# A change to a kernel

A Trainium2 kernel in raw Bass. Each change is traced through the code before it is run; then its result is given, and at the end why.

## The inputs

From the reference program:

~~~python
D_MODEL = 1024
BATCH = 1
SEQ = 512
DEPTH = 1
N_MEM = 256
A_HEADS = 8
HEAD_DIM = 64
A_WIDTH = A_HEADS * HEAD_DIM
IDX_HEADS = 4
IDX_DIM = 64
TOPK_MAX = 256
Q_BLOCK = 128
B_GROUPS = 8
B_WIDTH = D_MODEL - A_WIDTH
CONV_B_WIDTH = 31
MIX_WIDTH = A_WIDTH + B_WIDTH
ROPE_THETA = 500000.0
ROT_DIM = HEAD_DIM // 4
CROSS_HEADS = 4
CROSS_HEAD_DIM = D_MODEL // CROSS_HEADS
D_FF = 2816
FFN_CONV_WIDTH = 3
EPS = 1e-6
IN_SPLITS = (A_WIDTH, HEAD_DIM, HEAD_DIM, IDX_HEADS * IDX_DIM, IDX_DIM, IDX_HEADS, 2 * B_WIDTH)
IN_COLS = sum(IN_SPLITS)
CHUNK = 64
MIX_WIDTH_2 = D_MODEL
LRU_WIDTH = MIX_WIDTH_2 // 2
ATT_WIDTH = MIX_WIDTH_2 - LRU_WIDTH
LRU_BLOCKS = 8
LRU_BLOCK_W = LRU_WIDTH // LRU_BLOCKS
CONV_W = 4
LRU_C = 8.0
ATT_HEADS = 8
ATT_HEAD_DIM = ATT_WIDTH // ATT_HEADS
D_FF_2 = -(-8 * D_MODEL // (3 * 256)) * 256
IN_COLS_2 = 2 * LRU_WIDTH + 3 * ATT_WIDTH
_drawn_inputs = setup_inputs
def setup_inputs(seed=0):
    out = dict(first_inputs(seed))
    for name, value in second_inputs(seed + 1).items():
        if name != "x":
            out[name + "_2"] = value
    return out
def setup_inputs(seed=0):
    import zlib
    import numpy as np
    out = dict(_drawn_inputs(seed))
    spreads = {}
    factors = {'norm_mix_g': 2.844,
     'ln_b_g': 3.506,
     'ln_b_b': 3.075,
     'norm_cross_g': 8.0,
     'norm_mem_g': 8.0,
     'norm_ffn_g': 3.397,
     'ffn_conv_b': 4.715,
     'b_rg_2': 50.956,
     'b_ig_2': 27.656}
    for name, (base, spread) in spreads.items():
        noise = np.random.default_rng([zlib.crc32(name.encode()), seed]).standard_normal(out[name].shape)
        drawn = base * np.exp(spread * noise) if base else spread * noise
        out[name] = __import__('jax').numpy.asarray(drawn.astype(out[name].dtype))
    for name, factor in factors.items():
        out[name] = (out[name] * factor).astype(out[name].dtype)
    return out
~~~

## The kernel

This version passes the check below. Parts that the changes do not touch are left out, as marked.

~~~python
import numpy as np
import concourse.bass as bass
from concourse import mybir
# ... lines 4 to 9 stand in the diff
P = 128
T = 512
QB = T // P
D = 1024
KB = D // P
F = 2816
FB = F // P
FH = FB // 2
HALF = 64
A_HEADS = 8
IDX_HEADS = 4
# ... lines 21 to 32 left out
GEMMS = (("in", 16), ("kc", 8), ("vc", 8), ("out", 8), ("qc", 8), ("oc", 8), ("ffn", 2 * FB),
         ("down", 16), ("in2", 20), ("out2", 8), ("ffn2", 2 * FB), ("down2", 16))
CHUNK, TILE = {}, {}
_c = _t = 0
for _name, _n in GEMMS:
    CHUNK[_name], TILE[_name] = _c, _t
# ... lines 39 to 54 left out
        self.eng, self.sem, self.at = eng, sem, 0
# ... lines 56 to 60 left out
    def then(self, ins):
        self.step(ins)
        self.settle()
# ... lines 64 to 69 left out
def build(nc, w8, w11, xT, memT, mem, positions, params, blockdiag, out):
    ctx = ExitStack()
    with ctx:
        def sb(name, shape, dt=F32, where=ctx):
            return where.enter_context(nc.sbuf_tensor(name, shape, dt))
        def sem(name):
            return ctx.enter_context(nc.semaphore(name))
        sb("to_2048", [P, 224])
        weights_raw = sb("weights_raw", [P, 2, FH * P + P])
        weights_high = sb("weights_high", [P, 2, FH * P + P], F32R)
        weights_low = sb("weights_low", [P, 2, FH * P + P], F32R)
        residual = sb("residual", [P, KB, T])
        a_high = sb("a_high", [P, KB, T], F32R)
        a_low = sb("a_low", [P, KB, T], F32R)
        par = sb("par", [P, 336])
        small = sb("small", [P, 96])
        ident = sb("ident", [P, P])
        ones = sb("ones", [P, P])
        rotate = sb("rotate", [P, P])
# ... lines 89 to 95 stand in the diff
        def col(name, n=0, width=1):
            c = PCOL[name]
            return par[:, c + n:c + n + width]
        def dcol(name, n):
            return par[:, bass.ds(PCOL[name] + n, 1)]
        eps = small[:, 0:1]
        tok_sum = small[:, 1:7]
        tok_root = small[:, 7:13]
        tok_factor = small[:, 13:19]
# ... lines 105 to 119 left out
        vc = sb("vc", [P, MB, D], where=s12)
# ... lines 121 to 166 left out
        h_high = sb("h_high", [P, FB, T], F32R, s3)
        h_low = sb("h_low", [P, FB, T], F32R, s3)
        gated = sb("gated", [P, 528], where=s3)
        work = sb("work", [P, 2, T], where=s3)
        y_tok = sb("y_tok", [P, QB, D], where=s3)
# ... lines 172 to 191 left out
        acc = ctx.enter_context(nc.psum_tensor("acc", [P, 2, T], F32))
        aux = [ctx.enter_context(nc.psum_tensor(f"aux{i}", [P, T], F32)) for i in range(6)]
        chunk_landed = [sem("chunk_landed0"), sem("chunk_landed1")]
        weight_high = sem("weight_high")
        weight_low = sem("weight_low")
# ... lines 197 to 201 left out
        summed = sem("summed")
        sums_ready = sem("sums_ready")
        root_ready = sem("root_ready")
# ... lines 205 to 208 left out
        consts_ready = sem("consts_ready")
# ... lines 210 to 296 left out
        breaks = sem("breaks")
        taken = sem("taken")
        takenT = sem("takenT")
        takenT_ready = sem("takenT_ready")
        stick_heads = sem("stick_heads")
        att_out = sem("att_out")
# ... lines 303 to 311 stand in the diff
        SQ = {"out": 0, "wo": 8, "down": 16, "ylru": 32, "yatt": 36, "out2": 40, "down2": 48}
# ... lines 313 to 318 stand in the diff
        CONV = [(n, k) for n in (2, 3) for k in range(TAPS)] + [(1, k) for k in range(SHARED_TAPS, TAPS)]
        INDEX = [(qb, 2 * half + i) for half in range(2) for qb in range(1, QB) for i in range(2)]
        def adds_before(i):
            return sum(k > 0 for _, k in PRODUCTS[:i])
        FIRST_PLAN = [("tile", 0, 0, KB), ("tile", 1, 0, KB), ("tile", 2, 0, 4), ("sum",), ("key_turn", 0),
                      ("spread",), ("wi",), ("query_turn", 0), ("key", 0), ("query", 0), ("tile", 2, 4, KB),
# ... lines 325 to 328 left out
        FIRST_PLAN += [("causal",), ("glu_scale", 0)]
# ... lines 330 to 451 left out
        def _(sp):
            def load(m, s, src, cols):
                sp.wait_ge(weight_low, 2 * m + s - 1)
                sp.dma_start(weights_raw[:, s, 0:cols], src).then_inc(chunk_landed[s], 16)
            sp.dma_start(weights_raw[:, 0, 0:KB * P], w8[0]).then_inc(chunk_landed[0], 16)
            for k in range(KB):
                if k == 2:
                    sp.dma_start(weights_raw[:, 1, 0:KB * P], w8[1]).then_inc(chunk_landed[1], 16)
                sp.dma_start(residual[:, k], xT[:, k]).then_inc(x_in[k], 16)
# ... lines 461 to 467 left out
            with sp.Fori(0, 8) as m:
                for s in range(2):
                    load(m + CHUNK["down"] // 2, s,
                         w11[bass.ds(2 * m + s, 1)].rearrange("a p n -> (a p) n"), FH * P)
            with sp.Fori(CHUNK["in2"] // 2, CHUNK["down2"] // 2) as m:
                for s in range(2):
                    load(m, s, w8_chunk(2 * m + s - 16), KB * P)
            with sp.Fori(0, 8) as m:
                for s in range(2):
                    load(m + CHUNK["down2"] // 2, s,
                         w11[bass.ds(2 * m + s + 16, 1)].rearrange("a p n -> (a p) n"), FH * P)
            for tt in range(QB):
                sp.wait_ge(out_ready, tt + 1)
                sp.dma_start(out[tt * P:(tt + 1) * P, :], y_tok[:, tt]).then_inc(stored, 16)
            sp.wait_ge(stored, 16 * QB)
        @block.gpsimd
        def _(pool):
            made = [0]
            def then(ins):
                made[0] += 1
                ins.then_inc(consts_ready, 1)
                pool.wait_ge(consts_ready, made[0])
            g = nc.gpsimd
            then(g.memset(ident[:], 0.0))
            then(g.affine_select(out=ident[:], in_=ident[:], compare_op=ALU.not_equal, fill=1.0, base=0,
                                 pattern=[[-1, P]], channel_multiplier=1))
# ... lines 494 to 500 stand in the diff
                                 fill=-1.0, base=-8, pattern=[[-HALF, 2], [-1, 8]], channel_multiplier=1))
            then(g.affine_select(out=heads[:, :, 8:16], in_=heads[:, :, 8:16], compare_op=ALU.not_equal,
                                 fill=1.0, base=0, pattern=[[-HALF, 2], [-1, 8]], channel_multiplier=1))
            copies = twice[:].rearrange("p (a b) -> p a b", b=HALF)
            then(g.affine_select(out=copies, in_=copies, compare_op=ALU.not_equal, fill=1.0, base=0,
                                 pattern=[[0, 2], [-1, HALF]], channel_multiplier=1))
            both = rotate_twice[:].rearrange("p (a b) -> p a b", b=HALF)
            then(g.affine_select(out=both[:, :, 0:8], in_=both[:, :, 0:8], compare_op=ALU.not_equal,
                                 fill=-1.0, base=-8, pattern=[[0, 2], [-1, 8]], channel_multiplier=1))
            then(g.affine_select(out=both[:, :, 8:16], in_=both[:, :, 8:16], compare_op=ALU.not_equal,
                                 fill=1.0, base=0, pattern=[[0, 2], [-1, 8]], channel_multiplier=1))
# ... lines 512 to 517 stand in the diff
                g.tensor_tensor(weights_low[:, s, 0:cols], weights_raw[:, s, 0:cols],
                                weights_high[:, s, 0:cols].bitcast(F32), ALU.subtract
                                ).then_inc(weight_low, 1)
            def lows(first, end, cols):
                with pool.Fori(first // 2, end // 2) as m:
                    for s in range(2):
                        low(m, s, cols)
# ... lines 525 to 528 left out
            for what, *n in FIRST_PLAN:
# ... lines 530 to 532 left out
                elif what == "fill" and n[2] == KB:
# ... lines 534 to 536 left out
                elif what == "mem_scale":
                    for k in range(*n):
                        pool.wait_ge(memT_in, 16)
                        pool.wait_ge(params_in, 16)
                        g.tensor_scalar(mem_raw[:, k], mem_raw[:, k], col("g_mem", k), None, ALU.mult
# ... lines 542 to 547 left out
                elif what == "glu_scale":
                    b, s = j // 2, j % 2
                    pool.wait_ge(row_ready, 1)
                    pool.wait_ge(tile_out[s], TILE["in"] // 2 + 2 + b + 1)
# ... lines 552 to 557 left out
                elif what == "product" and PRODUCTS[j][1] > 0:
# ... lines 559 to 562 left out
                    g.tensor_tensor(conv[:, b], conv[:, b], product[:, j % 2], ALU.add
                                    ).then_inc(last_conv_steps, 1)
            for first, end, cols in ((CHUNK["out"] + 6, CHUNK["down"], KB * P),
                                     (CHUNK["down"], CHUNK["in2"], FH * P),
                                     (CHUNK["in2"], CHUNK["in2"] + 2, KB * P)):
                lows(first, end, cols)
            pool.wait_ge(chunk_done, CHUNK["in2"])
            for b in range(QB):
                g.memset(v2[:, b], 0.0).then_inc(v2_clear, 1)
                low(CHUNK["in2"] // 2 + 1 + b // 2, b % 2, KB * P)
# ... lines 573 to 579 stand in the diff
            own = Steps(act, act_steps)
            act.dma_start(par[:, 0:PCOLS], params).then_inc(params_in, 16)
            act.dma_start(sine[:].bitcast(I32), positions.partition_broadcast(P)).then_inc(positions_in, 16)
            def high(m, s, cols=KB * P):
                act.wait_ge(chunk_landed[s], 16 * (m + 1))
                act.wait_ge(chunk_done, 2 * m + s - 1)
                a.copy(weights_high[:, s, 0:cols], weights_raw[:, s, 0:cols]).then_inc(weight_high, 1)
            def high_next(m, s, cols=KB * P):
                high(m + 1, s, cols)
            def tile_done(m, s):
                act.wait_ge(chunk_done, 2 * m + s + 1)
            def first_high(s):
                act.wait_ge(chunk_landed[s], 16)
                a.copy(weights_high[:, s, 0:KB * P], weights_raw[:, s, 0:KB * P]).then_inc(weight_high, 1)
            def square_x(k):
                if k >= 4:
                    act.wait_ge(x_summed, max(k - 4, 1))
                a.activation(gate[:, k % 4], residual[:, k], ACT.Square).then_inc(x_squared, 1)
            act.wait_ge(consts_ready, 4)
            own.step(a.activation(tok_root[:, 5:6], eps, ACT.Sqrt))
            first_high(0)
            act.wait_ge(params_in, 16)
            for k in range(KB):
                act.wait_ge(x_in[k], 16)
                a.activation(a_high[:, k], residual[:, k], ACT.Copy, scale=col("g_mix", k)
# ... lines 605 to 611 left out
            def tile_ends(n):
# ... lines 613 to 620 left out
                if n < 4:
                    a.copy(dst, acc[:, n % 2]).then_inc(tile_out[n % 2], 1)
                    high_next(n // 2, n % 2)
                else:
                    high_next(n // 2, n % 2)
                    a.copy(dst, acc[:, n % 2]).then_inc(tile_out[n % 2], 1)
            def fill_ends(n):
                q = CHUNK["kc"] + n
                high_next(q // 2, q % 2)
                if n >= KB and n % 4 == 3:
                    act.wait_ge(chunk_done, q + 1)
                    act.wait_ge(mem_factor, 1)
                    for b in range(MB):
                        at_ = (n - KB) // 4 * T
                        a.activation(vc[:, b, at_:at_ + T], acc[:, b], ACT.Copy,
                                     scale=tok_factor[:, QB + b:QB + b + 1]).then_inc(tile_out[b], 1)
# ... lines 637 to 648 left out
            for what, *n in FIRST_PLAN:
# ... lines 650 to 666 left out
                elif what == "mem_high":
                    for k in range(*n):
                        act.wait_ge(mem_scaled, k + 1)
                        a.copy(m_high[:, k], mem_raw[:, k]).then_inc(mem_high, 1)
# ... lines 671 to 678 left out
                elif what == "index":
                    act.wait_ge(index_logits, j + 1)
                    w = (INDEX[j][0] + 1) * P
                    a.activation(aux[j % 4][:, 0:w], aux[j % 4][:, 0:w], ACT.Relu,
                                 scale=HALF ** -0.5 * IDX_HEADS ** -0.5).then_inc(rel_ready, 1)
# ... lines 684 to 688 left out
                elif what == "chosen":
                    act.wait_ge(angle_ready, 3)
                    a.activation(sp[:, 0:4], sp[:, 0:4], ACT.Exp, scale=-1.0).then_inc(softplus_exp, 1)
                elif what == "logits":
# ... lines 693 to 699 left out
                    a.activation(prob[:, j % 3, 0:w], masked[:, j % 2, 0:w], ACT.Exp, scale=-1.0,
                                 bias=least[:, j % 2:j % 2 + 1],
                                 accum_out=head_total[qb % 2][:, h:h + 1]).then_inc(prob_raw, 1)
                elif what == "prob":
# ... lines 704 to 707 left out
                    a.copy(probT[:, j % 2, 0:w], turn_bank(what, j)[:, 0:w]).then_inc(probT_ready, 1)
# ... lines 709 to 715 left out
                elif what == "heads":
# ... lines 717 to 719 left out
                    a.copy(att_inverse[:], turn_bank(what, j)[:]).then_inc(inverse_out, 1)
# ... lines 721 to 724 left out
                elif what == "mean":
                    for b in range(4):
                        act.wait_ge(centred, b + 1)
                        a.activation(gate[:, b], conv[:, b], ACT.Square).then_inc(centred_squared, 1)
# ... lines 729 to 732 left out
                elif what == "ln_spread":
                    for b in range(4):
                        act.wait_ge(ln_scaled, b + 1)
                        own.then(a.activation(conv[:, b], conv[:, b], ACT.Silu, scale=col("ln_g", b),
                                              bias=col("ln_b", b)))
                        a.copy(a_high[:, 4 + b], conv[:, b]).then_inc(b_high_ready, 1)
            def take_root(rt, bank, width):
                act.wait_ge(sums_ready, rt + 1)
                a.activation(tok_root[:, 0:QB], bank[:, 0:QB], ACT.Sqrt, scale=1.0 / width, bias=eps
                             ).then_inc(root_ready, 1)
            def residual_tile(m, s, n, sq, op, gain, dst):
                act.wait_ge(tile_out[s], m + 1)
                if sq is not None:
                    act.wait_ge(summed, sq + n)
                    a.activation(square[:], residual[:, bass.ds(n, 1)], ACT.Square
                                 ).then_inc(squared, 1)
                a.activation(dst[:, bass.ds(n, 1)], residual[:, bass.ds(n, 1)], ACT.Copy,
                             scale=dcol(gain, n)).then_inc(operand_high, 1)
# ... lines 751 to 755 left out
            def cross_step(step):
                if step < len(CROSS):
# ... lines 758 to 760 left out
                    a.activation(xprob[:, step % 3], xmasked[:, step % 2], ACT.Exp, scale=-1.0,
                                 bias=least[:, step % 2:step % 2 + 1],
# ... lines 763 to 773 left out
                if j >= 0 and j % QB == QB - 1:
                    h = CROSS[j][0]
                    for d in range(2):
                        act.wait_ge(x_heads_done, 2 * h + d + 1)
                        a.copy(o_high[:, 2 * h + d], aux[4 + d][:]).then_inc(operand_high, 1)
# ... lines 779 to 792 left out
            def ffn(name, dst, last_cols, rt, base_):
                def pair(m, n, first=False, cols=KB * P):
# ... lines 795 to 799 left out
                    else:
                        act.wait_ge(tile_out[0], TILE[name] // 2 + n + 1)
                    a.activation(work[:, 0], work[:, 0], ACT.Silu).then_inc(silu_ready, 1)
                    high_next(m, 1, cols)
                    act.wait_ge(hidden_ready, base_ + n + 1)
                    a.copy(dst[:, bass.ds(n, 1)], work[:, bass.ds(1, 1)]).then_inc(operand_high, 1)
                base = CHUNK[name] // 2
# ... lines 807 to 811 left out
            def down_tile(m, t, s, n, next_cols):
# ... lines 813 to 815 left out
                act.wait_ge(summed, SQ["down"] + 2 * n)
                a.activation(square[:], residual[:, bass.ds(n, 1)], ACT.Square).then_inc(squared, 1)
                a.activation(work[:, bass.ds(0, 1)], residual[:, bass.ds(n, 1)], ACT.Square,
                             scale=dcol("g_final", n)).then_inc(squared, 1)
                a.activation(a_high[:, bass.ds(n, 1)], residual[:, bass.ds(n, 1)], ACT.Copy,
                             scale=both_gains[:, bass.ds(n, 1)]).then_inc(operand_high, 1)
# ... lines 822 to 832 left out
            a.activation(tok_root[:, 0:QB], scaled_sum, ACT.Sqrt, scale=1.0 / D, bias=eps
                         ).then_inc(root_ready, 1)
# ... lines 835 to 838 left out
            def squares(src, n, before_, count, sem_):
                act.wait_ge(sem_, count)
                act.wait_ge(summed, before_)
                a.activation(square[:], src[:, n], ACT.Square).then_inc(squared, 1)
            def high_parts(src, block0):
                for n in range(4):
                    act.wait_ge(y_scaled, block0 + n + 1)
                    a.copy(y_high[:, block0 + n], src[:, n]).then_inc(operand_high, 1)
            def stick_step(step):
                if step % 8 == 3 and step > 3:
                    p = step // 8 - 1
                    act.wait_ge(stick_heads, 8 * (p + 1))
                    a.copy(q2[:, p], aux[4][:]).then_inc(att_out, 1)
                if step < len(STICK):
                    p, qb, sub = STICK[step]
# ... lines 854 to 857 left out
                    a.activation(take[:, step % 3, 0:w], aux[sub][:, 0:w], ACT.Sigmoid,
                                 scale=HALF ** -0.5).then_inc(breaks, 1)
                    if step >= 2:
                        act.wait_ge(taken, step - 1)
                    a.activation(stay[:, step % 2, 0:w], aux[sub][:, 0:w], ACT.Sigmoid,
                                 scale=-HALF ** -0.5).then_inc(breaks, 1)
                j = step - 2
                if 0 <= j < len(STICK):
# ... lines 866 to 869 left out
                    a.copy(takeT[:, j % 2, 0:w], aux[2 + j % 2][:, 0:w]).then_inc(takenT_ready, 1)
            for what, *n in REC_PLAN:
# ... lines 872 to 879 left out
                elif what == "gate":
# ... lines 881 to 884 left out
                    a.activation(gates[:, r], aux[2 + (2 * j + r) % 4][:], ACT.Sigmoid,
                                 bias=col(("b_rg", "b_ig")[r], j)).then_inc(lgates_ready, 1)
# ... lines 887 to 890 left out
                elif what == "turn":
# ... lines 892 to 894 left out
                    for sub in range(2):
                        a.copy(v2[:, :, 2 * j + sub, sub * HALF:(sub + 1) * HALF],
                               blocks[:, :, sub * HALF:(sub + 1) * HALF]).then_inc(v2_out, 1)
                elif what == "root":
                    act.wait_ge(tanh_ready, j + 1)
                    act.wait_ge(tanh_used, j + 1)
                    a.activation(body, body, ACT.Sqrt).then_inc(lroot_ready, 1)
                elif what == "square":
# ... lines 903 to 907 left out
                elif what == "lru_sum":
                    take_root(RT["ylru"], aux[5], 4 * P)
# ... lines 910 to 913 left out
                elif what == "att_sum":
                    take_root(RT["yatt"], aux[5], 4 * P)
                elif what == "att_scale":
                    high_parts(q2, 4)
            for n in range(KB):
                if n % 2:
                    q = CHUNK["out2"] + 4 + n // 2
                    high_next(q // 2, q % 2)
                residual_tile(TILE["out2"] // 2 + 4 + n // 2, n % 2, n, SQ["out2"], OP["out2"], "g_ffn2", a_high)
            ffn("ffn2", h_high, FH * P, RT["out2"], FB)
            def back(n):
# ... lines 925 to 937 stand in the diff
                if n >= 2:
                    act.wait_ge(outT_done, n - 1)
# ... lines 940 to 951 stand in the diff
            own = Steps(dve, dve_steps)
            own.step(v.memset(glu[:, :, 0:TAPS - 1], 0.0))
            own.step(v.memset(kiT[0:HALF, 1], 0.0))
            own.step(v.memset(kT[0:HALF, 1], 0.0))
            own.step(v.memset(v_pad[:, 0, :, HALF:P], 0.0))
# ... lines 957 to 959 left out
            def add_x(j):
# ... lines 961 to 963 left out
                other = square_sum[:] if j > 1 else gate[:, 0]
                v.tensor_tensor(square_sum[:], other, gate[:, j % 4], ALU.add).then_inc(x_summed, 1)
            dve.wait_ge(params_in, 16)
            for k in range(KB):
                dve.wait_ge(x_in[k], 16)
                dve.wait_ge(operand_high, OP["x"] + k + 1)
                v.scalar_tensor_tensor(a_low[:, k], residual[:, k], col("g_mix", k),
# ... lines 971 to 978 left out
            own.then(v.tensor_scalar(sine[:], cosine[:], col("freq"), None, ALU.mult))
# ... lines 980 to 992 left out
            def rope(t, plain, table, bank):
# ... lines 994 to 997 left out
                v.tensor_tensor(t, t, bank, ALU.add).then_inc(roped, 1)
# ... lines 999 to 1034 left out
            for what, *n in FIRST_PLAN:
                j = n[0] if n else 0
                if what == "sum":
                    dve.wait_ge(token_root, 1)
                    v.reciprocal(tok_factor[:, 0:QB], tok_root[:, 0:QB]).then_inc(x_factor, 1)
# ... lines 1040 to 1053 left out
                elif what == "v":
                    dve.wait_ge(v_done, 1)
                    blocks = aux[5][:].rearrange("p (b f) -> p b f", f=P)
                    for sub in range(2):
                        v.tensor_tensor(v_pad[:, sub, :, sub * HALF:(sub + 1) * HALF], blocks[:, :, HALF:P],
                                        by_token(tok_factor, HALF), ALU.mult).then_inc(v_out, 1)
# ... lines 1060 to 1095 left out
                elif what == "mem_root":
                    dve.wait_ge(mem_root, 1)
                    v.reciprocal(tok_factor[:, QB:QB + MB], tok_root[:, QB:QB + MB]).then_inc(mem_factor, 1)
# ... lines 1099 to 1106 left out
                elif what == "logits":
# ... lines 1108 to 1115 left out
                    v.tensor_tensor_reduce(out=masked[:, j % 2, 0:w], in0=aux[h % 2][:, 0:w], in1=mask,
                                           scale=-HALF ** -0.5, scalar=3e38, op0=ALU.add, op1=ALU.min,
# ... lines 1118 to 1121 left out
                elif what == "total":
# ... lines 1123 to 1125 left out
                    v.reciprocal(head_inverse, head_total[j % 2]).then_inc(inverse_ready, 1)
# ... lines 1127 to 1138 left out
                elif what == "mean":
                    dve.wait_ge(mean_ready, 1)
                    for b in range(4):
                        v.scalar_tensor_tensor(conv[:, b], aux[5][:], -1.0 / (4 * P), conv[:, b], ALU.mult,
                                               ALU.add).then_inc(centred, 1)
                elif what == "variance":
                    dve.wait_ge(ln_root, 1)
                    v.reciprocal(tok_factor[:, 0:QB], tok_root[:, 0:QB]).then_inc(ln_factor, 1)
# ... lines 1147 to 1162 left out
            def token_factor(rt):
                dve.wait_ge(root_ready, rt + 1)
                v.reciprocal(tok_factor[:, 0:QB], tok_root[:, 0:QB]).then_inc(factor_ready, 1)
# ... lines 1166 to 1174 left out
            def add_squares(count, total_, squares, to=None):
                dve.wait_ge(squared, count)
                v.tensor_tensor(total_ if to is None else to, total_, squares, ALU.add).then_inc(summed, 1)
# ... lines 1178 to 1181 left out
            def second_half(name, to, gain, dst_high, dst_low):
                own.then(v.memset(aux[5][:], 0.0))
                for n in range(KB):
# ... lines 1185 to 1191 left out
                    dve.wait_ge(summed, SQ[to] + n + 1)
# ... lines 1193 to 1231 left out
            def ffn(name, dst_high, dst_low, op, base, taps):
                def pair(i):
# ... lines 1234 to 1238 left out
                    if taps:
# ... lines 1240 to 1245 left out
                        v.scalar_tensor_tensor(work[:, 0], gated[:, 0:T], dcol("fconv_w", c), work[:, 0],
                                               ALU.mult, ALU.add).then_inc(gate_ready, 1)
                    dve.wait_ge(chunk_done, CHUNK[name] + 2 * i + 2)
                    v.tensor_tensor(work[:, 1], acc[:, 1], row_factor[:], ALU.mult).then_inc(tile_out[1], 1)
                    dve.wait_ge(tile_out[1], t + 1)
                    dve.wait_ge(silu_ready, base + i + 1)
                    v.tensor_tensor(work[:, 1], work[:, 1], work[:, 0], ALU.mult).then_inc(hidden_ready, 1)
                    dve.wait_ge(hidden_ready, base + i + 1)
# ... lines 1254 to 1276 left out
            def down(i):
                for s in range(2):
# ... lines 1279 to 1283 left out
                    dve.wait_ge(summed, SQ["down"] + 2 * n + 2)
            own.run(0, KB // 2, 0, down)
            dve.wait_ge(root_ready, RT["down"] + 1)
            v.reciprocal(first_factor, tok_root[:, 0:QB]).then_inc(factor_ready, 1)
            dve.wait_ge(factor_ready, RT["down"] + 1)
            dve.wait_ge(sums_ready, RT["down"] + 2)
            own.then(v.tensor_tensor(scaled_sum, aux[1][:, 0:QB], first_factor, ALU.mult))
            v.tensor_tensor(scaled_sum, scaled_sum, first_factor, ALU.mult).then_inc(rescaled, 1)
            dve.wait_ge(root_ready, RT["down"] + 2)
# ... lines 1293 to 1295 left out
            dve.wait_ge(factor_spread, RT["down"] + 2)
# ... lines 1297 to 1300 left out
            def out_of(n, dst):
                dve.wait_ge(chunk_done, CHUNK["in2"] + n + 1)
                v.tensor_tensor(dst, acc[:, n % 2], row_factor[:], ALU.mult).then_inc(tile_out[n % 2], 1)
                dve.wait_ge(tile_out[n % 2], TILE["in2"] // 2 + n // 2 + 1)
# ... lines 1305 to 1315 left out
            def stick_step(step):
                if step >= len(STICK):
                    return
                p, qb, sub = STICK[step]
# ... lines 1320 to 1324 left out
                back = stay[:, i, 0:w][:, ::-1]
# ... lines 1326 to 1328 left out
            for what, *n in REC_PLAN:
# ... lines 1330 to 1358 left out
                elif what == "before":
                    dve.wait_ge(tanh_ready, j + 1)
                    v.tensor_scalar(inverse_sum[:, j], body, 1.0, None, ALU.add).then_inc(tanh_used, 1)
# ... lines 1362 to 1384 left out
                elif what == "square":
                    at_ = squares_before(what, j) + 1
                    add_squares(at_, square_sum[:], square[:])
                    dve.wait_ge(summed, at_)
# ... lines 1389 to 1393 left out
                elif what == "lru_spread":
                    token_factor(RT["ylru"])
                elif what == "att_spread":
                    token_factor(RT["yatt"])
                elif what == "lru_scale":
                    scale_parts(RT["ylru"], lru_gate, "g_lru")
                elif what == "lru_low":
                    low_parts(lru_gate, OP["ylru"], 0)
                elif what == "att_square":
                    if j < 3:
                        at_ = squares_before(what, j) + 1
                        add_squares(at_, xc[:, 0], square[:])
                        dve.wait_ge(summed, at_)
                elif what == "att_scale":
                    dve.wait_ge(sums_ready, RT["yatt"] + 1)
                    v.memset(small[:, 95:96], 0.0).then_inc(summed, 1)
                    dve.wait_ge(factor_spread, RT["yatt"] + 1)
                    for n in range(5):
                        if n < 4:
                            v.scalar_tensor_tensor(q2[:, n], q2[:, n], col("g_att", n), aux[5][:], ALU.mult,
                                                   ALU.mult).then_inc(y_scaled, 1)
                        if n:
                            dve.wait_ge(operand_high, OP["yatt"] + n)
                            v.tensor_tensor(y_low[:, 3 + n], q2[:, n - 1], y_high[:, 3 + n].bitcast(F32),
                                            ALU.subtract).then_inc(operand_low, 1)
            second_half("out2", "out2", "g_ffn2", a_high, a_low)
# ... lines 1420 to 1435 stand in the diff
            A = (a_high, a_low)
            B = (b_high, b_low)
            M = (m_high, m_low)
            O = (o_high, o_low)
            Y = (y_high, y_low)
            H = (h_high, h_low)
            def chunk(m, s, blocks, bank, operand, k0=0, start=True, stop=True, ready=None, cols=T,
                      first=0, opens=0, closes=None):
                pe.wait_ge(weight_low, 2 * m + s + 1)
                high, low = operand
                closes = (FH if blocks == FH else KB) - 1 if closes is None else closes
                for k in range(first, blocks):
                    if ready is not None:
                        pe.wait_ge(operand_low, ready + k + 1)
                    wide = slice(k * P, (k + 1) * P)
                    passes = ((weights_high, high), (weights_high, low), (weights_low, high))
                    for n, (w, x_) in enumerate(passes):
                        last = t_.matmul(acc[:, bank, 0:cols], w[:, s, wide], x_[:, k0 + k, 0:cols],
# ... lines 1454 to 1457 left out
            def free(bank, t):
                pe.wait_ge(tile_out[bank], t)
            def gemm_pair(name, i, operand, cols=T):
                m, t = CHUNK[name] // 2 + i, TILE[name] // 2 + i
# ... lines 1462 to 1464 left out
            def gemm(name, pairs, operand, ready=None, sums=None, spreads=None, cols=T):
                m, t = CHUNK[name] // 2, TILE[name] // 2
                free(0, t)
                chunk(m, 0, KB, 0, operand, ready=ready, cols=cols)
                if sums:
                    sums()
                free(1, t)
                chunk(m, 1, SPREAD, 1, operand, cols=cols)
                if spreads:
                    spreads()
                chunk(m, 1, KB, 1, operand, cols=cols, first=SPREAD)
                if pairs > 1:
                    with pe.Fori(1, pairs) as i:
                        gemm_pair(name, i, operand, cols=cols)
            def sum_features(count, src, bank):
                pe.wait_ge(summed, count)
                for tt in range(QB):
                    last = t_.matmul(bank[:, tt:tt + 1], src[:, tt * P:(tt + 1) * P],
                                     ones[:, 0:1], start=True, stop=True)
                last.then_inc(sums_ready, 1)
            def spread(factor, bank):
                for tt in range(QB):
                    last = t_.transpose(bank[:, tt * P:(tt + 1) * P],
                                        factor[:, tt:tt + 1].broadcast_to([P, P]), ident[:])
                return last
            def spread_factor(rt, bank):
                pe.wait_ge(factor_ready, rt + 1)
                spread(tok_factor, bank).then_inc(factor_spread, 1)
# ... lines 1493 to 1499 stand in the diff
                    pe.wait_ge(weight_high, s + 1)
                    pe.wait_ge(operand_high, OP["x"] + k + 1)
                    t_.matmul(acc[:, s], weights_high[:, s, k * P:(k + 1) * P], a_high[:, k], start=k == 0,
                              stop=False)
                for k in range(KB):
                    pe.wait_ge(operand_low, OP["x"] + k + 1)
                    for s in range(2):
                        t_.matmul(acc[:, s], weights_high[:, s, k * P:(k + 1) * P], a_low[:, k], start=False,
                                  stop=False)
                for s in range(2):
                    pe.wait_ge(weight_low, s + 1)
                    for k in range(KB):
                        last = t_.matmul(acc[:, s], weights_low[:, s, k * P:(k + 1) * P], a_high[:, k],
                                         start=False, stop=k == KB - 1)
                    last.then_inc(chunk_done, 1)
            def in_tile(n, k, end):
                m, s = n // 2, n % 2
                if k == 0:
                    free(s, m)
                chunk(m, s, end, s, A, first=k)
            def blocks_of(src, bank):
                for b in range(QB):
                    last = t_.transpose(bank[:, b * P:(b + 1) * P], src[:, b * P:(b + 1) * P], ident[:])
                return last
            def memory(n, k, end):
# ... lines 1525 to 1536 left out
                pe.wait_ge(weight_low, q + 1)
                i = k // 4
                for b in range(MB):
                    rows, wide = slice(b * P, (b + 1) * P), slice(i * T, (i + 1) * T)
# ... lines 1541 to 1555 left out
            def half_tile(name, kind, c, t, k0, end, operand, block0, sem_, before_):
# ... lines 1557 to 1559 left out
                pe.wait_ge(weight_low, q + 1)
                high, low = operand
                for k in range(k0, end):
                    pe.wait_ge(sem_, before_(k))
                    wide = slice((4 * t + k) * P, (4 * t + k + 1) * P)
# ... lines 1565 to 1570 left out
            for what, *n in FIRST_PLAN:
# ... lines 1572 to 1583 left out
                elif what == "spread":
                    pe.wait_ge(x_factor, 1)
                    spread(tok_factor, aux[5]).then_inc(x_spread, 1)
# ... lines 1587 to 1672 left out
                elif what == "ln_spread":
                    pe.wait_ge(ln_factor, 1)
                    spread(tok_factor, aux[5]).then_inc(ln_spread, 1)
# ... lines 1676 to 1680 left out
            def cross_step(step):
                if step < len(CROSS):
                    h, qb = CROSS[step]
                    if qb == 0:
                        for s in range(2):
                            pe.wait_ge(tile_out[s], TILE["qc"] // 2 + h + 1)
# ... lines 1687 to 1740 left out
            def down(name, n, t, s, ready=None, between=None):
                m = CHUNK[name] // 2 + n
                free(s, t)
                for half in range(2):
                    chunk(m, half, FH, s, H, k0=half * FH, start=half == 0, stop=half == 1,
                          ready=None if ready is None else ready + half * FH)
                    if between and half == 0:
                        between()
            def down_gemm(name, ready, after=None):
                for s in range(2):
                    down(name, s, TILE[name] // 2, s, ready=ready if s == 0 else None)
                with pe.Fori(1, KB // 2) as i:
                    for s in range(2):
                        down(name, 2 * i + s, TILE[name] // 2 + i, s)
            down_gemm("down", OP["h"])
            def two_sums():
                sum_features(SQ["down"] + 2 * KB, square_sum[:], aux[0])
                sum_features(SQ["down"] + 2 * KB, work[:, 1], aux[1])
            def two_factors():
                pe.wait_ge(factor_ready, RT["down"] + 2)
                spread(first_factor, aux[1]).then_inc(factor_spread, 1)
                spread(tok_factor, aux[0]).then_inc(factor_spread, 1)
            gemm("in2", 1, A, OP["down"], sums=two_sums, spreads=two_factors)
            def in2_tile(n, k, end):
                m, s = CHUNK["in2"] // 2 + n // 2, n % 2
                if k == 0:
                    free(s, TILE["in2"] // 2 + n // 2)
                chunk(m, s, end, s, A, first=k)
            def out2_half(kind, c, t, k0, end):
# ... lines 1770 to 1775 stand in the diff
                    if step % 8 == 0:
                        pe.wait_ge(v2_out, 2 * (p + 1))
                        for n in (9 + 3 * p, 10 + 3 * p):
                            pe.wait_ge(tile_out[n % 2], TILE["in2"] // 2 + n // 2 + 1)
                    if step >= 2:
                        pe.wait_ge(breaks, 2 * (step - 1))
# ... lines 1782 to 1788 stand in the diff
                    pe.wait_ge(taken, j + 1)
                    if j >= 2:
                        pe.wait_ge(takenT_ready, j - 1)
                    for b in range(STICK[j][1] + 1):
                        last = t_.transpose(aux[2 + j % 2][:, b * P:(b + 1) * P],
                                            take[:, j % 3, b * P:(b + 1) * P], ident[:])
                    last.then_inc(takenT, 1)
                j = step - 3
                if 0 <= j < len(STICK):
                    p, qb, sub = STICK[j]
# ... lines 1799 to 1801 left out
                    for b in range(qb + 1):
                        last = t_.matmul(aux[4][:, qb * P:(qb + 1) * P], v2[:, b, 2 * p + sub],
                                         takeT[:, j % 2, b * P:(b + 1) * P],
                                         start=sub == 0 and b == 0, stop=sub == 1 and b == qb)
                    last.then_inc(stick_heads, 1)
            for what, *n in REC_PLAN:
# ... lines 1808 to 1810 left out
                elif what == "half":
# ... lines 1812 to 1819 left out
                elif what == "turn":
                    pe.wait_ge(tile_out[j % 2], TILE["in2"] // 2 + (8 + 3 * j) // 2 + 1)
# ... lines 1822 to 1836 left out
                elif what == "lru_spread":
                    spread_factor(RT["ylru"], aux[5])
                elif what == "att_spread":
                    spread_factor(RT["yatt"], aux[5])
                elif what == "att_sum":
                    pe.wait_ge(v2_out, 8)
                    pe.wait_ge(squared, squares_before("att_square", 3) + 1)
                    pe.wait_ge(summed, squares_before("att_square", 3))
                    for tt in range(QB):
                        span = slice(tt * P, (tt + 1) * P)
                        t_.matmul(aux[5][:, tt:tt + 1], xc[:, 0, span], ones[:, 0:1], start=True, stop=False)
                        last = t_.matmul(aux[5][:, tt:tt + 1], square[:, span], ones[:, 0:1], start=False,
# ... lines 1849 to 1856 left out
            gemm("ffn2", FB, A, OP["out2"],
                 sums=lambda: sum_features(SQ["out2"] + KB, square_sum[:], aux[0]),
                 spreads=lambda: spread_factor(RT["out2"], aux[0]))
            def turn_out(n):
                pe.wait_ge(out_scaled, n + 1)
                if n >= 2:
                    pe.wait_ge(outT_out, n - 1)
                for b in range(QB):
# ... lines 1865 to 1879 stand in the diff
    return cut.reshape(len(starts), rows, P, width).transpose(0, 2, 1, 3).reshape(len(starts), P, -1)
def _row_pairs(w):
    cut = w.reshape(4, 2, P, 2, T)
    return cut.transpose(3, 0, 2, 1, 4).reshape(8, P, -1)
def _columns(v):
# ... lines 1885 to 1906 left out
        both = np.stack([_column_blocks(gate, every), _column_blocks(up, every)], 1)
# ... lines 1908 to 1949 left out
~~~

## The check

Each version is built for the chip and then run in the instruction-level simulator with its race detector on. The run must end, and the outputs must be finite and agree with the reference within bounds. A version can fail by a data race, a semaphore race, a deadlock, NaN or inf, wrong values, a read of memory that it has not written, or a refusal by the build. The simulator fills memory that was never written with NaN and refuses most reads of bytes that still belong to an earlier tile.

## Change 1, to the kernel above

~~~diff
--- before.py
+++ after.py
@@ -4,6 +4,7 @@
 from contextlib import ExitStack
 F32 = mybir.dt.float32
 F32R = mybir.dt.float32r
+BF16 = mybir.dt.bfloat16
 I32 = mybir.dt.int32
 ALU = mybir.AluOpType
 ACT = mybir.ActivationFunctionType
@@ -89,7 +90,8 @@
         twice = sb("twice", [P, P])
         rotate_twice = sb("rotate_twice", [P, P])
         causal = sb("causal", [P, P])
-        strict = sb("strict", [P, P])
+        strict = sb("strict", [P, P], BF16)
+        ident16 = sb("ident16", [P, P], BF16)
         row_factor = sb("row_factor", [P, T])
         square = sb("square", [P, T])
         square_sum = sb("square_sum", [P, T])
@@ -303,9 +305,16 @@
         out_scaled = sem("out_scaled")
         outT_done = sem("outT_done")
         outT_out = sem("outT_out")
-        out_sums = sem("out_sums")
         out_ready = sem("out_ready")
         stored = sem("stored")
+        last_done = sem("last_done")
+        last_out = sem("last_out")
+        last_squared = sem("last_squared")
+        last_gained = sem("last_gained")
+        last_turned = sem("last_turned")
+        last_back = sem("last_back")
+        last_sums = sem("last_sums")
+        last_root = sem("last_root")
         OP = {"x": 0, "a": 8, "out": 12, "oc": 20, "wo": 28, "h": 36,
               "down": 58, "ylru": 66, "yatt": 70, "out2": 74, "h2": 82}
         HALVES = {"out": 0, "oc": 8, "out2": 16}
@@ -313,6 +322,7 @@
         RT = {"out": 0, "wo": 1, "down": 2, "ylru": 4, "yatt": 5, "out2": 6, "down2": 7}
         DSA = [(qb, h) for qb in range(QB) for h in range(A_HEADS)]
         CROSS = [(h, qb) for h in range(X_HEADS) for qb in range(QB)]
+        LAST = [slice(h * T // 2, (h + 1) * T // 2) for h in range(2)]
         STICK = [(p, qb, sub) for p in range(4) for qb in range(QB) for sub in range(2)]
         SHARED_TAPS = 9
         PRODUCTS = [(1, k) for k in range(SHARED_TAPS)] + [(0, k) for k in range(TAPS)]
@@ -494,7 +504,7 @@
             then(g.memset(eps, EPS))
             then(g.memset(half_pi, float(np.pi / 2)))
             then(g.memset(ones[:], 1.0))
-            for t in (rotate, twice, rotate_twice, causal, strict):
+            for t in (rotate, twice, rotate_twice, causal, strict, ident16):
                 then(g.memset(t[:], 0.0))
             heads = rotate[:].rearrange("p (a b) -> p a b", b=HALF)
             then(g.affine_select(out=heads[:, :, 0:8], in_=heads[:, :, 0:8], compare_op=ALU.not_equal,
@@ -512,6 +522,8 @@
             then(g.affine_select(out=causal[:], in_=causal[:], compare_op=ALU.is_ge, fill=NEG, base=0,
                                  pattern=[[-1, P]], channel_multiplier=1))
             then(g.affine_select(out=strict[:], in_=strict[:], compare_op=ALU.is_gt, fill=NEG, base=0,
+                                 pattern=[[-1, P]], channel_multiplier=1))
+            then(g.affine_select(out=ident16[:], in_=ident16[:], compare_op=ALU.not_equal, fill=1.0, base=0,
                                  pattern=[[-1, P]], channel_multiplier=1))
             def low(m, s, cols):
                 pool.wait_ge(weight_high, 2 * m + s + 1)
@@ -573,7 +585,7 @@
             for first, end, cols in ((CHUNK["in2"] + 6, CHUNK["down2"], KB * P),
                                      (CHUNK["down2"], CHUNKS, FH * P)):
                 lows(first, end, cols)
-        NCONST = 17
+        NCONST = 19
         @block.scalar
         def _(act):
             a = nc.scalar
@@ -925,13 +937,11 @@
                 act.wait_ge(outT_done, n + 1)
                 a.copy(y_tok[:, :, n * P:(n + 1) * P],
                        aux[2 + n % 2][:].rearrange("p (b f) -> p b f", f=P)).then_inc(outT_out, 1)
-            def last_tile(m, t, s, n, more=True):
-                if more:
-                    high(m + 1, 0, FH * P)
+            def last_tile(m, t, s, n):
+                high(m + 1, 0, FH * P)
                 if n:
                     back(n - 1)
-                if more:
-                    high(m + 1, 1, FH * P)
+                high(m + 1, 1, FH * P)
                 act.wait_ge(tile_out[s], t + 1)
                 act.wait_ge(summed, SQ["down2"] + n)
                 a.activation(square[:], residual[:, bass.ds(n, 1)], ACT.Square).then_inc(squared, 1)
@@ -940,12 +950,22 @@
                 a.activation(work[:, s], residual[:, bass.ds(n, 1)], ACT.Copy,
                              scale=dcol("g_final2", n)).then_inc(out_scaled, 1)
             own.then(a.activation(tok_root[:, QB:QB + 1], eps, ACT.Sqrt))
-            for n in range(KB):
-                last_tile(CHUNK["down2"] // 2 + n, TILE["down2"] // 2 + n // 2, n % 2, n, n < KB - 1)
-            back(KB - 1)
-            act.wait_ge(out_sums, 1)
-            a.activation(tok_root[:, 0:QB], aux[0][:, 0:QB], ACT.Sqrt, scale=1.0 / D, bias=eps
-                         ).then_inc(root_ready, 1)
+            for n in range(KB - 1):
+                last_tile(CHUNK["down2"] // 2 + n, TILE["down2"] // 2 + n // 2, n % 2, n)
+            back(KB - 2)
+            act.wait_ge(summed, SQ["down2"] + KB - 1)
+            act.wait_ge(outT_done, KB - 2)
+            for h, cols in enumerate(LAST):
+                act.wait_ge(last_out, h + 1)
+                a.activation(square[:, cols], residual[:, KB - 1, cols], ACT.Square).then_inc(last_squared, 1)
+                a.activation(work[:, (KB - 1) % 2, cols], residual[:, KB - 1, cols], ACT.Copy,
+                             scale=col("g_final2", KB - 1)).then_inc(last_gained, 1)
+                act.wait_ge(last_turned, h + 1)
+                a.copy(y_tok[:, 2 * h:2 * h + 2, (KB - 1) * P:D],
+                       aux[3][:, cols].rearrange("p (b f) -> p b f", f=P)).then_inc(last_back, 1)
+                act.wait_ge(last_sums, h + 1)
+                a.activation(tok_root[:, 2 * h:2 * h + 2], aux[0][:, 2 * h:2 * h + 2], ACT.Sqrt,
+                             scale=1.0 / D, bias=eps).then_inc(last_root, 1)
         @block.vector
         def _(dve):
             v = nc.vector
@@ -1420,16 +1440,21 @@
             new_factor(RT["out2"])
             ffn("ffn2", h_high, h_low, OP["h2"], FB, False)
             own.then(v.memset(square_sum[:], 0.0))
-            for n in range(KB):
+            for n in range(KB - 1):
                 residual_tile(CHUNK["down2"] + 2 * n + 2, TILE["down2"] // 2 + n // 2, n % 2, n)
                 add_squares(SQ["down2"] + n + 1, square_sum[:], square[:])
                 dve.wait_ge(summed, SQ["down2"] + n + 1)
-            dve.wait_ge(root_ready, RT["down2"] + 1)
-            own.then(v.reciprocal(tok_factor[:, 0:QB], tok_root[:, 0:QB]))
-            dve.wait_ge(outT_out, KB)
-            for tt in range(QB):
-                v.tensor_scalar(y_tok[:, tt], y_tok[:, tt], tok_factor[:, tt:tt + 1], None, ALU.mult
-                                ).then_inc(out_ready, 1)
+            dve.wait_ge(outT_out, KB - 1)
+            for h, cols in enumerate(LAST):
+                dve.wait_ge(last_done, h + 1)
+                v.tensor_tensor(residual[:, KB - 1, cols], acc[:, (KB - 1) % 2, cols], residual[:, KB - 1, cols],
+                                ALU.add).then_inc(last_out, 1)
+                dve.wait_ge(last_root, h + 1)
+                own.then(v.reciprocal(tok_factor[:, 2 * h:2 * h + 2], tok_root[:, 2 * h:2 * h + 2]))
+                dve.wait_ge(last_back, h + 1)
+                for tt in (2 * h, 2 * h + 1):
+                    v.tensor_scalar(y_tok[:, tt], y_tok[:, tt], tok_factor[:, tt:tt + 1], None, ALU.mult
+                                    ).then_inc(out_ready, 1)
         @block.tensor
         def _(pe):
             t_ = nc.tensor
@@ -1493,7 +1518,7 @@
             pe.wait_ge(consts_ready, 2)
             for _ in range(12):
                 t_.matmul(aux[0][:, 0:P], ident[:], ident[:], start=True, stop=True)
-            pe.wait_ge(consts_ready, NCONST)
+            pe.wait_ge(consts_ready, NCONST - 1)
             def first_tiles():
                 order = [(0, 0), (1, 0), (0, 1), (1, 1)] + [(k, s) for k in range(2, KB) for s in range(2)]
                 for k, s in order:
@@ -1770,6 +1795,7 @@
                 half_tile("out2", kind, c, t, k0, end, Y, 4 * kind, operand_low,
                           lambda k: OP[("ylru", "yatt")[kind]] + k + 1)
             pe.wait_ge(blockdiag_in, 16)
+            pe.wait_ge(consts_ready, NCONST)
             def stick_step(step):
                 if step < len(STICK):
                     p, qb, sub = STICK[step]
@@ -1782,7 +1808,7 @@
                     w, rows = (qb + 1) * P, slice(sub * HALF, (sub + 1) * HALF)
                     t_.matmul(aux[sub][:, 0:w], q2[rows, p, qb * P:(qb + 1) * P], k2[rows, p, 0:w],
                               start=True, stop=False)
-                    t_.matmul(aux[sub][:, w - P:w], ident[:], strict[:], start=False, stop=True
+                    t_.matmul(aux[sub][:, w - P:w], ident16[:], strict[:], start=False, stop=True
                               ).then_inc(sticks, 1)
                 j = step - 2
                 if 0 <= j < len(STICK):
@@ -1865,15 +1891,43 @@
                     last = t_.transpose(aux[2 + n % 2][:, b * P:(b + 1) * P],
                                         work[:, n % 2, b * P:(b + 1) * P], ident[:])
                 last.then_inc(outT_done, 1)
-            for n in range(KB):
+            for n in range(KB - 1):
                 down("down2", n, TILE["down2"] // 2 + n // 2, n % 2, ready=OP["h2"] if n == 0 else None,
                      between=(lambda: turn_out(n - 1)) if n else None)
-            turn_out(KB - 1)
-            pe.wait_ge(summed, SQ["down2"] + KB)
-            for tt in range(QB):
-                last = t_.matmul(aux[0][:, tt:tt + 1], square_sum[:, tt * P:(tt + 1) * P], ones[:, 0:1],
-                                 start=True, stop=True)
-            last.then_inc(out_sums, 1)
+            def last_rows(h):
+                pe.wait_ge(summed, SQ["down2"] + KB - 1)
+                pe.wait_ge(last_squared, h + 1)
+                for tt in (2 * h, 2 * h + 1):
+                    t_.matmul(aux[0][:, tt:tt + 1], square_sum[:, tt * P:(tt + 1) * P], ones[:, 0:1],
+                              start=True, stop=False)
+                    last = t_.matmul(aux[0][:, tt:tt + 1], square[:, tt * P:(tt + 1) * P], ones[:, 0:1],
+                                     start=False, stop=True)
+                last.then_inc(last_sums, 1)
+                pe.wait_ge(last_gained, h + 1)
+                pe.wait_ge(outT_out, KB - 2)
+                for tt in (2 * h, 2 * h + 1):
+                    last = t_.transpose(aux[3][:, tt * P:(tt + 1) * P], work[:, (KB - 1) % 2, tt * P:(tt + 1) * P],
+                                        ident[:])
+                last.then_inc(last_turned, 1)
+            s, m = (KB - 1) % 2, CHUNK["down2"] // 2 + KB - 1
+            free(s, TILE["down2"] // 2 + (KB - 1) // 2)
+            for h, cols in enumerate(LAST):
+                for half in range(2):
+                    pe.wait_ge(weight_low, 2 * m + half + 1)
+                    for k in range(FH):
+                        wide = slice(k * P, (k + 1) * P)
+                        for i, (w, x_) in enumerate(((weights_high, h_high), (weights_high, h_low),
+                                                     (weights_low, h_high))):
+                            last = t_.matmul(acc[:, s, cols], w[:, half, wide], x_[:, half * FH + k, cols],
+                                             start=half == 0 and k == 0 and i == 0,
+                                             stop=half == 1 and k == FH - 1 and i == 2)
+                    if half == 0:
+                        if h:
+                            last_rows(0)
+                        else:
+                            turn_out(KB - 2)
+                last.then_inc(last_done, 1)
+            last_rows(1)
 def _column_blocks(w, starts, width=P):
     rows = w.shape[0] // P
     cut = np.stack([w[:, s:s + width] for s in starts])
~~~

### Trace

1. Hunks, in order.
- BF16 is defined. `strict` becomes bfloat16, and `ident16` [128,128] bfloat16 is added.
- `out_sums` goes. Eight semaphores `last_*` come.
- `LAST` = columns 0:256 and 256:512.
- Pool: one more memset and one more `affine_select`. NCONST goes from 17 to 19.
- ACT: `last_tile` runs for n = 0..6. The eighth tile is done in halves over `square`, `work[:,1]`, `y_tok`, `aux[3]`, `aux[0]`.
- DVE: loop to n = 6, then halves over `acc[:,1]`, `residual[:,7]`, `tok_root`, `tok_factor`, `y_tok`.
- PE: the early wait is NCONST-1, with a wait for NCONST before the stick steps. The mask matmul uses `ident16`. The last down tile is split by columns in `acc` bank 1, with `last_rows` writing `aux[0]` and `aux[3]`.

2. Space. `strict` shrinks from 512 to 256 bytes per partition and `ident16` takes 256, so growth is zero.

3. Is the constant count right? Increments: ident 2, eps, half_pi and ones give 5, six memsets give 11, heads 13, copies 14, both 16, causal 17, strict 18, ident16 19. `then` waits after each one, so value 18 means everything but the final `affine_select`. The new reader of `ident16` sits behind `pe.wait_ge(consts_ready, NCONST)`, 19, reached with no help from PE. Closed.

4. Is the bfloat16 mask legal and right? Both operands of `t_.matmul(aux[sub][:, w - P:w], ident16[:], strict[:], start=False, stop=True)` are bfloat16, the output is fp32 PSUM, and the first matmul with `start=True` has set the bits. The identity is exact. NEG stands in unseen lines; if it is a large finite negative, bfloat16 keeps its range and rounding is harmless to a sigmoid. Other readers of `strict` may stand in left-out lines.

5. Are the last weights present? For n = 6, `high(m + 1, 0, FH * P)` and `high(m + 1, 1, FH * P)` produce pair m_last. They wait for `chunk_done` 2·m_last-1 and 2·m_last, both met by earlier chunks. The last tile increments `chunk_done` no more; DVE's largest visible wait in this phase belongs to n = 6, `CHUNK["down2"] + 14`, which is met. PE waits `weight_low` 2m+1 and 2m+2. Both slots stay loaded for the second column half, since no later `high` exists.

6. Does PE take bank 1 too early? `free(1, TILE["down2"] // 2 + 3)`: tiles 1, 3 and 5 give three releases, so bank 1 is free. Tile 6 lies in bank 0.

7. Deadlock? PE h=0, half 0, then `turn_out(6)`: needs `out_scaled` 7 from ACT's `last_tile` 6, and `outT_out` 5. ACT `back(6)` then gives `outT_out` 7, which lets DVE past `dve.wait_ge(outT_out, KB - 1)`. PE finishes h=0 and gives `last_done` 1. DVE gives `last_out` 1, and ACT gives `last_squared` 1 and `last_gained` 1. PE, after h=1 half 0, runs `last_rows(0)` and gives `last_sums` 1 and `last_turned` 1. ACT gives `last_back` 1 and `last_root` 1; DVE scales rows 0 and 1 and goes on to `last_done` 2. PE's h=1 matmuls wait on nothing of DVE's. The chain ends with `last_rows(1)` and `out_ready` 4. No cycle.

8. SBUF reuse. `square` is rewritten after `summed` SQ+7, when DVE has consumed tile 6. `work[:,1]` was read by `turn_out(5)`, and `outT_done` 6 covers it. The h=1 writes use other columns than PE's reads for h=0. ACT writes block 7 of `y_tok` rows 0 and 1 before `last_back` 1, and DVE scales after it; blocks 0..6 are covered by `outT_out` 7. All ordered.

9. Do `aux[3]` and `aux[0]` collide? `aux[3]` was last read by `back(5)`, and `outT_out` 6 is waited for. For h=1, PE's writes to `aux[0]` wait for `last_squared` 2, which needs `last_out` 2, which DVE issues only after `last_root` 1. Its transposes wait for `last_gained` 2, from an ACT instruction behind the `last_back` 1 copy in ACT's FIFO. Neither bank has a reader while PE writes.

10. Does `acc` bank 1 get the same care? One bank is 512 fp32 per partition, so `acc[:,1,0:256]` and `acc[:,1,256:512]` share bank 1 in all four quadrants. After h=0, `last.then_inc(last_done, 1)` fires. DVE then runs `v.tensor_tensor(residual[:, KB - 1, cols], acc[:, (KB - 1) % 2, cols], ...)`, reading columns 0:256. PE's next instructions are h=1, half=0. The wait there is `weight_low` 2m+1, already true, so 33 matmuls into columns 256:512 follow at once. PE looks at nothing from DVE until `last_rows(0)`, after all 33.

11. Could another wait separate them? `free` is called once, before the h loop. `last_out` is never waited for by PE. DVE's other gate, `outT_out` 7, comes from `turn_out(6)`, halfway through h=0, so DVE is usually ready when `last_done` becomes 1. The DVE read and the PE writes therefore run together, unordered. The Trainium skill's PSUM page says a TensorE write and a VectorE read on one bank and quadrant collide even at disjoint columns, raise an error and may return wrong data.

12. Written bits. The h=1 `start=True` clears the bits of the whole bank, but the h=0 group has closed and no matmul adds to columns 0:256 again. Data stay, so arithmetic alone would be right. In `last_rows`, each column's pair (`start=True`, then `start=False`) finishes before the next column starts. The sum is `square_sum` of tiles 0..6 plus tile 7's square: complete.

13. Weighing. Constants, counts, waits, values and buffer reuse all close. What stays open is DVE reading half of `acc` bank 1 while PE fills the other half. The byte ranges are disjoint, so a detector working only by bytes would let it through; one that counts PSUM banks stops there. The forecast is a PSUM bank conflict at the last down tile, with some doubt over the detector's granularity.

Verdict before the run: it fails with a data race (chance of passing: 36 in 100).

### Result

The version failed with a data race.

~~~text
PsumBankConflict: PSUM bank conflict (core 0): DVE READ(acc) and the earlier PE WRITE(acc) both use PSUM bank 1, partitions 0-31, and nothing orders them: the earlier instruction is PE instruction #5807 and engine DVE is only synchronized with PE instructions through #5788.
Prior Instruction I-8990 :  PE Matmult out=[dt.float32@acc_set+768:[[1024, 128], [1, 256]]] in=[dt.float32r@h_high_set+3328:[[11264, 128], [1, 256]], dt.float32r@weights_high_set+768:[[3072, 128], [1, 128]]] start_tensor_calc=False stop_tensor_calc=False tile_size=(128, 128) tile_position=(0, 0) 
Current Instruction I-4130 : DVE TensorTensor wait:S[last_done]>=1 out=[dt.float32@residual_set+3584:[[4096, 128], [1, 256]]] in=[dt.float32@acc_set+512:[[1024, 128], [1, 256]], dt.float32@residual_set+3584:[[4096, 128], [1, 256]]] op=AluOpType.add  update:S[last_out]++1
~~~

## Trying a fix

Steps 10 and 11 found it: `acc_set+512` is DVE's `last_done` 1 read of bank 1, `acc_set+768` the second column half's write there. PE #5807 is the nineteenth instruction after #5788. The halves need separate banks; `acc` bank 0 serves, once tile 6 releases it.

~~~diff
--- before.py
+++ after.py
@@ -1448,5 +1448,5 @@
             for h, cols in enumerate(LAST):
                 dve.wait_ge(last_done, h + 1)
-                v.tensor_tensor(residual[:, KB - 1, cols], acc[:, (KB - 1) % 2, cols], residual[:, KB - 1, cols],
+                v.tensor_tensor(residual[:, KB - 1, cols], acc[:, 1 - h, cols], residual[:, KB - 1, cols],
                                 ALU.add).then_inc(last_out, 1)
                 dve.wait_ge(last_root, h + 1)
@@ -1910,7 +1910,8 @@
                                         ident[:])
                 last.then_inc(last_turned, 1)
-            s, m = (KB - 1) % 2, CHUNK["down2"] // 2 + KB - 1
-            free(s, TILE["down2"] // 2 + (KB - 1) // 2)
+            m = CHUNK["down2"] // 2 + KB - 1
             for h, cols in enumerate(LAST):
+                s = 1 - h
+                free(s, TILE["down2"] // 2 + (KB - 1) // 2 + h)
                 for half in range(2):
                     pe.wait_ge(weight_low, 2 * m + half + 1)
~~~

Half 0 stays in bank 1 and half 1 goes to bank 0, so DVE's read and PE's 66 later matmuls use different banks. The new wait, `tile_out[0]` at the down2 base plus 4, is met by tile 6's release, which `turn_out(6)` already needs through `out_scaled` 7, so no deadlock is added. `aux[0]` and `aux[3]` stay ordered through `last_out` 2. The remaining risk is a fault that this one hid, in values or in left-out lines. Chance of passing: 88 in 100.

The patched version passed the check.

The run confirms that the separate banks remove the conflict, though the patched version was not run on a chip. This cures the fault: the reader and the writer no longer share a bank, and the overlap of VectorE's first half with TensorE's second is kept. The added wait, for tile 6's release of bank 0, is already met through `out_scaled` 7. A PE wait for `last_out` 1 before the second half would also order them, at the price of that overlap.

## Why change 1 failed

The deciding rule is the one in the message: two engines' accesses to one PSUM bank and quadrant need an order, even at disjoint columns. The Trainium skill's PSUM page states it too. Before the change the eighth tile was a single group, read whole, and TensorE wrote no `acc` bank after it; earlier tiles alternated banks behind `free`.

On a chip, by that page, an overlap raises `PSUM_COLLISION`, and a colliding read mostly gets wrong data (not run).

The trace in hindsight. The forecast was right. Steps 10 and 11 decided it, and both hold. The recount agrees elsewhere too: 19 constants, three earlier releases of bank 1, `chunk_done` offset 14, `outT_out` 7. One sentence of step 7 is too wide: "PE's h=1 matmuls wait on nothing of DVE's" holds for the first 33 only, as step 10 has it. The other 33 stand behind `last_rows(0)`, whose wait for `last_squared` 1 needs DVE's `last_out` 1. DVE gives that without waiting for any h=1 matmul, so there is still no cycle. The result settles step 13's doubt, "a detector working only by bytes would let it through": this one counts banks. Step 4 rested on the unseen value of NEG and on possible unseen readers of `strict`; the patched version keeps that bfloat16 mask and passes, so the check accepts it.

To carry over. When a PSUM tile is split by columns so that one engine drains the first part while TensorE fills the second, check the bank index of both parts: disjoint columns of one bank and quadrant still conflict, so the parts need different banks or a wait between them.
